# A change to a kernel

A Trainium2 kernel in raw Bass. Each change is traced through the code before it is run; then its result is given, and at the end why.

## The inputs

From the reference program:

~~~python
D_MODEL = 1024
BATCH = 1
SEQ = 512
DEPTH = 2
GRID_W = 64
CTX_LEN = 256
SSD_HEADS = 16
SSD_HEAD_DIM = 64
SSD_INNER = SSD_HEADS * SSD_HEAD_DIM
SSD_GROUPS = 2
SSD_STATE = 128
SSD_CONV = 5
SSD_CHUNK = 128
SSD_XBC = SSD_INNER + 2 * SSD_GROUPS * SSD_STATE
HG_HEADS = 8
HG_DK = 128
HG_DV = D_MODEL // HG_HEADS
HG_INNER_K = HG_HEADS * HG_DK
HG_INNER_V = HG_HEADS * HG_DV
HG_CHUNK = 64
IN_SIZES = (SSD_INNER, SSD_XBC, 2 * SSD_HEADS, HG_INNER_K, 2 * HG_INNER_K, HG_INNER_V, HG_INNER_V)
IN_TOTAL = sum(IN_SIZES)
MIX_OUT = SSD_INNER + HG_INNER_V
CONF_KERNEL = 31
D_FF = 2816
FFN_CONV = 3
N_EVEN = (DEPTH + 1) // 2
N_ODD = DEPTH // 2
ALPHA = (2 * DEPTH) ** 0.25
BETA = (8 * DEPTH) ** -0.25
EPS = 1e-5
F32 = jnp.float32
_first_inputs = first_inputs
_narrow_inputs = first_inputs
DEPTH_2 = 1
HEAD_DIM = 64
NSA_HEADS = 6
NSA_KV_HEADS = 2
NSA_GROUP = NSA_HEADS // NSA_KV_HEADS
RWKV_HEADS = 4
MOBA_HEADS = 6
D_NSA = NSA_HEADS * HEAD_DIM
CMP_LEN = 32
BIG = 1e9
def setup_inputs(seed=0):
    out = dict(first_inputs(seed))
    for name, value in second_inputs(seed + 1).items():
        if name != "x":
            out[name + "_2"] = value
    return out
def setup_inputs(seed=0):
    import zlib
    import numpy as np
    out = dict(_drawn_inputs(seed))
    spreads = {}
    factors = {'ssd_d': 8.0, 'nsa_cmp_pos_2': 2.858}
    for name, (base, spread) in spreads.items():
        noise = np.random.default_rng([zlib.crc32(name.encode()), seed]).standard_normal(out[name].shape)
        drawn = base * np.exp(spread * noise) if base else spread * noise
        out[name] = jnp.asarray(drawn.astype(out[name].dtype))
    for name, factor in factors.items():
        out[name] = (out[name] * factor).astype(out[name].dtype)
    return out
~~~

## The kernel

This version passes the check below. Parts that the changes do not touch are left out, as marked.

~~~python
from contextlib import ExitStack, contextmanager
import numpy as np
import concourse.bass as bass
from concourse import mybir
F32 = mybir.dt.float32
F32R = mybir.dt.float32r
U32 = mybir.dt.uint32
ALU = mybir.AluOpType
ACT = mybir.ActivationFunctionType
AX_X = mybir.AxisListType.X
P = 128
D = 1024
DT = D // P
SEQ = 512
# ... lines 15 to 19 left out
D_FF = 2816
# ... lines 21 to 23 left out
SSD_HEADS = 16
# ... lines 25 to 29 left out
SSD_K = 5
HG_HEADS = 8
MIX_AT = {}
at = 0
for part, size in (("z", SSD_IN), ("xbc", SSD_XBC), ("dt", 2 * SSD_HEADS), ("q", D), ("f", 2 * D), ("v", D), ("g", D)):
    MIX_AT[part] = at
    at += size
CONF_K = 31
CHUNK = 128
# ... lines 39 to 41 left out
NORM_EPS = 1e-6
# ... lines 43 to 47 left out
TT = SEQ // P
AT2 = {}
at = 0
for part, size in (("q", 384), ("kc", 128), ("vc", 128), ("ks", 128), ("vs", 128), ("kw", 128), ("vw", 128), ("gt", 18),
                   ("rw", 896), ("mq", 384), ("mk", 384), ("mv", 384)):
# ... lines 53 to 56 left out
ALWAYS = len(CONST)
# ... lines 58 to 72 left out
COL_AT = {}
at = 0
for name, (rows, length) in COLS.items():
# ... lines 76 to 104 left out
    for name, (rows, length) in COLS.items():
# ... lines 106 to 109 left out
LINE = 256
class Core:
    def __init__(self, nc, ctx):
        self.nc = nc
        self.stages = self.rooms = 0
        self.banks = [ctx.enter_context(nc.psum_tensor(f"bank{i}", [P, SEQ], F32)) for i in range(8)]
        self.const_sb = ctx.enter_context(nc.sbuf_tensor("const_sb", [P, ALWAYS, P], F32, align_bytes=LINE))
        self.some = {}
        self.cols_sb = ctx.enter_context(nc.sbuf_tensor("cols_sb", [P, N_COLS], F32))
        ctx.enter_context(nc.sbuf_tensor("arena", [P, ARENA // 4], F32, side="right", align_bytes=LINE))
# ... lines 120 to 131 left out
    def const(self, name):
        return self.const_sb[:, CONST_AT[name], :] if CONST_AT[name] < ALWAYS else self.some[name]
# ... lines 134 to 146 left out
    def col(self, name, tile, row=0):
# ... lines 148 to 150 left out
    def room(self, side=None, **shapes):
        self.rooms += 1
        n = self.rooms
        with ExitStack() as ctx:
            yield [ctx.enter_context(self.nc.sbuf_tensor(f"{name}_{n}", shape, F32, side=side, align_bytes=LINE)) for name, shape in shapes.items()]
# ... lines 156 to 169 left out
    def some_parts(self, **shapes):
        self.rooms += 1
        n = self.rooms
        with ExitStack() as ctx:
            yield [ctx.enter_context(self.nc.sbuf_tensor(f"{name}_{n}", shape, F32R, align_bytes=LINE)) for name, shape in shapes.items()]
    @contextmanager
    def stage(self, *names):
        self.stages += 1
        with self.nc.cleanup_on_exit():
            sems = [self.nc.alloc_semaphore(f"{n}_{self.stages}") for n in names]
# ... lines 180 to 189 left out
def three_passes(pe, bank, weights, acts, start, stop):
    pe.matmul(bank, weights[0], acts[0], start=start, stop=False)
    pe.matmul(bank, weights[0], acts[1], start=False, stop=False)
    return pe.matmul(bank, weights[1], acts[0], start=False, stop=stop)
def fill(pe, core, bank, count):
    for _ in range(count):
        pe.matmul(bank[:, :], core.const("ident"), core.const_sb[:, 0:TT, :].rearrange("p n q -> p (n q)"), start=True, stop=True)
def split_half(dve, slab, high, low, half, count, high_done, low_done):
    kt = slab.shape[1]
# ... lines 199 to 202 left out
def gemm(core, name, weights, acts, spans, out, tiles, unroll, bias=None, func=ACT.Identity, more=None,
         at=None, extra=(), dve_behind=None, act_behind=None, scale=lambda u: 1.0, also=()):
    kt = weights.shape[0] // P
# ... lines 206 to 212 left out
    at = at or (lambda tile: tile * P)
    with core.room(**{f"{name}_ring": [P, rings, kt, P]}) as (ring,), \
# ... lines 215 to 218 left out
        halves = [slice(0, kt // 2), slice(kt // 2, kt)]
        def bank(u, n):
            return core.banks[u * len(spans) + n][:, 0:spans[n][1]]
        def taken(k, n):
            start, size = spans[n]
            if isinstance(acts, list):
                source, at, start = acts[n], k, 0
            else:
                source, at = (more, k - DT) if more and k >= DT else (acts, k)
# ... lines 228 to 302 left out
def gemm_tokens(core, name, weights, acts, tiles, out, slabs, beside=None):
    w = weights if len(weights.shape) == 3 else weights.rearrange("(k p) f -> p k f", p=P)
    kt = w.shape[1]
# ... lines 306 to 308 left out
    def tokens(part, k, t):
        source, t = (sources[0], t) if t < TT else (sources[1], t - TT)
# ... lines 311 to 358 left out
class LayerFeed:
    def __init__(self, core, x, parts, form, scale, bias, func=ACT.Identity, stats=None):
        self.rstd, self.mean = stats or (core.banks[6][:, :], core.banks[7][:, :])
        self.x, self.parts, self.form, self.scale, self.bias, self.func = x, parts, form, scale, bias, func
    names = ["scaled", "centered", "formed", "fed_high", "fed"]
    take_at = {3: 0, 5: 1, 7: 2}
    def dve(self, dve, scaled, centered, formed, fed_high, fed, take_low=None):
        x, form = self.x, self.form
        def center(k):
# ... lines 368 to 389 left out
    def act(self, act, scaled, centered, formed, fed_high, fed, take_high=None):
        for k in range(DT):
# ... lines 392 to 394 left out
            act.activation(self.form[:, k % 2, :], self.x[:, k, :], self.func, scale=self.scale(k), bias=self.bias(k))\
               .then_inc(formed, 1)
            act.activation(self.parts[0][:, k, :], self.x[:, k, :], self.func, scale=self.scale(k), bias=self.bias(k))\
# ... lines 398 to 400 left out
class RootFeed:
    def __init__(self, core, x, parts, form, gain, rstd=None):
        self.rstd = core.banks[6][:, :] if rstd is None else rstd
        self.x, self.parts, self.form, self.gain = x, parts, form, gain
    names = ["formed", "fed_high", "fed"]
    def dve(self, dve, formed, fed_high, fed):
        def low(k):
            dve.wait_ge(fed_high, k + 1)
            dve.tensor_tensor(self.parts[1][:, k, :], self.form[:, k % 2, :], self.parts[0][:, k, :].bitcast(F32), ALU.subtract)\
# ... lines 410 to 422 left out
class PlainFeed:
# ... lines 424 to 426 left out
    def dve(self, dve, fed_high, fed):
        for k in range(DT):
            dve.wait_ge(fed_high, k + 1)
            dve.tensor_tensor(self.parts[1][:, k, :], self.x[:, k, :], self.parts[0][:, k, :].bitcast(F32), ALU.subtract).then_inc(fed, 1)
# ... lines 431 to 433 left out
def closing(core, name, weights, acts, x, gate=None, center=True, eps=EPS, ahead=0, nxt=None, source=None, feed=None, rest=None, sq=None, lead=None,
            slots=3):
    kt = weights.shape[0] // P
    w = weights.rearrange("(k p) f -> p k f", p=P)
    per = kt if kt <= 8 else kt // 2
    bounds, units, pieces, piece_of = [], [], [], {}
    for t in range(DT):
        first = min(max(ahead - t * kt, 0), kt)
        if first:
            bounds.append((t, 0, first, True))
        bounds += [(t, k0, min(k0 + per, kt), False) for k0 in range(first, kt, per)]
    if lead:
        bounds[1], bounds[2] = bounds[2], bounds[1]
    for t, k0, k1, prepared in bounds:
        if prepared:
            units.append((t, k0, k1, None))
        else:
            piece_of[len(pieces)] = len(units)
            units.append((t, k0, k1, len(pieces)))
            pieces.append((t, k0, k1))
    ends = {t: max(u for u, unit in enumerate(units) if unit[0] == t) for t in range(DT)}
    early = [u for u, unit in enumerate(units) if unit[3] is None]
# ... lines 456 to 462 stand in the diff
    names += lead.names if lead else []
    rows = {f"{name}_ring": [P, 2, per, P], f"{name}_shift": [P, SEQ], f"{name}_stat": [P, 7, TT], f"{name}_eps": [P, 1]}
    if sq is None:
        rows[f"{name}_sq"] = [P, 2, SEQ]
    with core.room(**rows) as (ring, shift, stat, eps_col, *own), \
# ... lines 468 to 475 stand in the diff
        feed_sems = extra[:len(feed.names)] if feed else []
        rest_sems = extra[len(feed_sems):] if rest else []
# ... lines 478 to 484 stand in the diff
                t, k0, k1 = pieces[n]
                if n >= 2 + ready:
                    sp.wait_ge(piece_low, n - 1 - ready)
                sp.dma_start(ring[:, n % 2, 0:k1 - k0], w[:, k0:k1, t * P:(t + 1) * P]).then_inc(piece_in[n % 2], 16)
            fetch(ready)
            fetch(ready + 1)
            if source is not None and not lead:
                sp.dma_start(x[:], source).then_inc(x_in, 16)
            for n in range(ready + 2, len(pieces)):
                fetch(n)
                if n == ready + 3 and lead:
                    sp.wait_ge(lead.fed_in(lead_sems), DT)
                    sp.dma_start(x[:], source).then_inc(x_in, 16)
                if n == ready + 3 and nxt is not None:
                    for slot in range(2):
                        sp.dma_start(core.pre_ring[:, slot], nxt[slot]).then_inc(next_in, 16)
        if lead:
            @block.gpsimd
            def _(pool):
                lead.pool(pool, lead_sems)
                pool.wait_ge(x_in, 16)
                for k in range(DT):
                    pool.tensor_scalar(x[:, k, :], x[:, k, :], ALPHA, None, ALU.mult).then_inc(x_ready, 1)
        @block.tensor
        def _(pe):
            def tile_bank(t):
                return core.banks[t % 4][:, :]
            def part(u, k):
                t, k0, k1, n = units[u]
                if n is None:
                    at = t * kt + k
                    return core.pre_high[:, at // DT, at % DT, :], core.pre_low[:, at // DT, at % DT, :]
                return high[n % slots][:, k - k0, :], low[n % slots][:, k - k0, :]
            def product(u, k):
                t = units[u][0]
# ... lines 520 to 547 stand in the diff
                for k in range(kt):
                    pe.wait_ge(feed_sems[-1], k + 1)
                    for u in range(2):
                        product(u, k)
                start = 2
            if lead:
                fill(pe, core, total, 2)
                for k in range(2 * DT):
                    lead.pe_beside(pe, k, lead_sems)
                    pe.wait_ge(lead.fed_in(lead_sems), k + 1)
                    for u in range(2):
                        if k == DT:
                            pe.wait_ge(piece_low, u + 1)
                        product(u + 2 * (k // DT), k)
                start = 4
            for t in range(DT):
                if t >= 4:
                    if center and t < 6:
                        pe.wait_ge(taken, t - 3)
                    else:
                        pe.wait_ge(r_done, t - 3)
# ... lines 569 to 595 stand in the diff
                t, k0, k1 = pieces[n]
                act.wait_ge(piece_in[n % 2], 16 * ((n - ready) // 2 + 1))
                if n >= slots:
                    act.wait_ge(used, piece_of[n - slots] + 1)
                act.activation(high[n % slots][:, 0:k1 - k0], ring[:, n % 2, 0:k1 - k0], ACT.Copy).then_inc(piece_high, 1)
            def square(k):
                act.wait_ge(r_done, k + 1)
                if k >= 2:
                    act.wait_ge(squares_up, max(k - 2, 1))
                act.activation(sq[:, k % 2, :], x[:, k, :], ACT.Square).then_inc(squared, 1)
            if feed and center:
# ... lines 607 to 613 left out
            elif not (feed and center):
                for n in range(slots):
                    take_high(n)
            if source is not None and not lead:
                act.wait_ge(x_in, 16)
                for k in range(DT):
                    act.activation(x[:, k, :], x[:, k, :], ACT.Identity, scale=ALPHA).then_inc(x_ready, 1)
            for u, (t, _, _, n) in enumerate(units):
                if n is not None and taken_first <= n + slots < len(pieces):
                    take_high(n + slots)
                if u == ends[t]:
                    if center and t == 1:
                        square(0)
                        square(1)
                    elif t < DT - 1 and not (center and t == 0):
                        square(t)
                    if t == 4 and nxt is not None:
                        act.wait_ge(next_in, 32)
                        if early:
                            act.wait_ge(used, early[-1] + 1)
                        for slot in range(2):
# ... lines 635 to 643 stand in the diff
                t, k0, k1 = pieces[n]
                dve.wait_ge(piece_high, n + 1 - ready)
                dve.tensor_tensor(low[n % slots][:, 0:k1 - k0], ring[:, n % 2, 0:k1 - k0],
                                  high[n % slots][:, 0:k1 - k0].bitcast(F32), ALU.subtract).then_inc(piece_low, 1)
            def subtract(k):
                if k < 2:
                    dve.wait_ge(taken, k + 1)
                dve.wait_ge(shift_done, 1)
                if source is not None:
                    dve.wait_ge(x_ready, k + 1)
                dve.tensor_tensor(x[:, k, :], x[:, k, :], shift[:, :], ALU.subtract).then_inc(r_done if k < 2 else shifted, 1)
            def take_residual(t):
                dve.wait_ge(used, ends[t] + 1)
                if source is not None:
                    dve.wait_ge(x_ready, t + 1)
                if center and t >= 2:
                    dve.wait_ge(shifted, t - 1)
                done = taken if center and t < 2 else r_done
                bank = core.banks[t % 4][:, :]
                if gate is None:
                    dve.tensor_tensor(x[:, t, :], bank, x[:, t, :], ALU.add).then_inc(done, 1)
# ... lines 665 to 670 stand in the diff
                first = k == 1
                if center:
                    dve.wait_ge(r_done, k + 1)
                    if not first:
                        dve.wait_ge(summed_up, k - 1)
                    dve.tensor_tensor(body[:, :], x[:, 0, :] if first else body[:, :], x[:, k, :], ALU.add).then_inc(summed_up, 1)
                dve.wait_ge(squared, k + 1)
                if not first:
                    dve.wait_ge(squares_up, k - 1)
                dve.tensor_tensor(body_sq[:, :], sq[:, 0, :] if first else body_sq[:, :], sq[:, k % 2, :], ALU.add)\
                   .then_inc(squares_up, 1)
            dve.memset(eps_col[:, :], eps).then_inc(eps_in, 1)
            if feed and center:
# ... lines 684 to 687 left out
                rest.dve(dve, take_low, *rest_sems)
            elif lead:
                lead.dve(dve, take_low, lead_sems)
            elif not (feed and center):
# ... lines 692 to 698 stand in the diff
                if u == ends[t]:
                    if center and t == 1:
                        dve.wait_ge(first_sum, 1)
                        dve.tensor_scalar(shift[:, :], total[:, :], 1.0 / P, None, ALU.mult).then_inc(shift_done, 1)
                        for k in range(3):
                            subtract(k)
                    elif center and 2 <= t < DT - 1:
                        subtract(t + 1)
                    if t < DT - 1:
                        add_up(t)
                    if t == 4 and nxt is not None:
                        for slot in range(2):
# ... lines 711 to 742 stand in the diff
        self.core, self.h, self.pad, self.acc, self.val, self.lit = core, h, pad, acc, val, lit
        self.taps, self.late, self.conv_w, self.conv_b, self.func = taps, late, conv_w, conv_b, func
    def pe_before(self, pe, t, value_in, tapped0, tapped1, active, products, high, low):
        if t == 3:
# ... lines 747 to 750 left out
    def act(self, act, take_high, value_in, tapped0, tapped1, active, products, high, low):
        act.activation(self.val[:, 1, :], self.core.banks[3][:, :], ACT.Identity).then_inc(value_in, 1)
        take_high(0)
        for j in range(2):
            if len(self.late[0] + self.late[1]):
                act.wait_ge((tapped0, tapped1)[j], len(self.late[0] + self.late[1]))
            act.activation(self.lit[:, j, :], self.acc[:, j, :], self.func, bias=self.conv_b(FT - 2 + j)).then_inc(active, 1)
# ... lines 758 to 762 left out
    def dve(self, dve, take_low, value_in, tapped0, tapped1, active, products, high, low):
        tapped = [tapped0, tapped1]
        done = 0
        for g, group in enumerate(self.late):
# ... lines 767 to 783 left out
        for j in range(2):
            dve.wait_ge(high, j + 1)
            dve.tensor_tensor(self.h[1][:, FT - 2 + j, :], self.lit[:, j, :], self.h[0][:, FT - 2 + j, :].bitcast(F32),
                              ALU.subtract).then_inc(low, 1)
# ... lines 788 to 794 left out
def glu_ffn(core, name, w_up, gate_at, value_at, w_down, make_feed, x, renew, width, interior, taps, middle, conv_w, conv_b, func,
# ... lines 796 to 802 left out
    with core.split_room(**{f"{name}_h": [P, FT, SEQ]}) as (h,), \
            core.room(**{f"{name}_pad": [P, 2, width], f"{name}_acc": [P, 2, SEQ], f"{name}_val": [P, 2, SEQ],
                         f"{name}_lit": [P, 2, SEQ]}) as (pad, acc, val, lit):
        with core.split_room(**{f"{name}_x": [P, DT, SEQ], f"{name}_w": [P, 2, DT, P]}) as (parts, (high, low)):
            feed = make_feed(parts, lit)
            names = ["slab_in0", "slab_in1", "high_done", "low_done", "tile_done", "banks_free", "bordered", "padded", "tapped0",
                     "tapped1", "active", "products", "h_high", "h_low", "slots_refilled", "next_in", "next_high"]
# ... lines 810 to 979 left out
def conformer_gate(core, w1, w2, x, renew, make_feed, conv):
    half = CONF_K // 2
# ... lines 982 to 996 left out
    with core.split_room(conf_x=[P, DT, SEQ], conf_w=[P, 2, DT, P]) as (parts, (high, low)), \
# ... lines 998 to 1000 left out
        with core.stage(*names, *feed.names) as (block, *sems):
# ... lines 1002 to 1007 left out
            total, squares = core.banks[6], core.banks[7]
# ... lines 1009 to 1076 left out
            def _(act):
# ... lines 1078 to 1082 left out
                def make_diag(j):
                    if j >= 2:
                        act.wait_ge(pe_tapped, j - 1)
                    for i, n in enumerate(theirs(j)):
                        done = act.activation(diag[:, j % 2, i, :], core.const("ident"), ACT.Copy,
                                              scale=core.col("conf_dw_w", j, n))
                    done.then_inc(diag_done, 1)
                def square(k):
                    act.wait_ge(r_done, k + 1)
                    if k >= 2:
                        act.wait_ge(summed, k - 1)
                    act.activation(sq[:, k % 2, :], conv[:, k, :], ACT.Square).then_inc(squared, 1)
# ... lines 1095 to 1100 left out
                for j in range(DT):
# ... lines 1102 to 1110 left out
                    act.activation(conv[:, j, :], pad[:, j % pads, half:half + SEQ], ACT.Identity,
                                   scale=core.col("conf_dw_w", j, half), bias=core.col("conf_dw_b", j)).then_inc(begun, 1)
# ... lines 1113 to 1133 left out
            def _(dve):
                count = [0]
# ... lines 1136 to 1148 left out
                def subtract(k):
# ... lines 1150 to 1204 left out
def second_entry(core, x, gain, bias):
    with core.room(se_sq=[P, 2, SEQ]) as (sq,):
        with core.stage("scaled", "centered", "formed_x", "squared", "summed", "var_done", "root_done") as (
# ... lines 1208 to 1223 left out
            def square(act, k):
                act.wait_ge(formed_x, k + 1)
                if k >= 2:
                    act.wait_ge(summed, k - 1)
                act.activation(sq[:, k % 2, :], x[:, k, :], ACT.Square).then_inc(squared, 1)
# ... lines 1229 to 1259 left out
def spread(ap, axis, count):
# ... lines 1261 to 1273 left out
class Modulation:
    def __init__(self, core, ada_w, mods, sources):
        self.core, self.mods, self.sources = core, mods, sources
# ... lines 1277 to 1281 left out
        s, part = n // 2, n % 2
        at = s % ADA_SLABS * ADA_W
        return self.w[s // ADA_SLABS][:, part * DT // 2:(part + 1) * DT // 2, at:at + ADA_W]
    def sums(self, pe, bank, slot, part, row, start, stop):
# ... lines 1286 to 1297 left out
    def bias(self, dve, bank, first, count):
# ... lines 1299 to 1312 left out
class Folds:
    names = ["scaled", "folded"]
    def __init__(self, core, mods):
        self.core, self.mods = core, mods
        self.gated_bias = core.in_arena("gated_bias", [P, DT], F32, ARENA - DT * 4)
    def pool(self, pool, scaled, folded):
        core, mods = self.core, self.mods
        for n, (layer, part) in enumerate(((0, 3), (1, 0), (1, 3))):
            shift, scale = [mods[layer][:, (part + e) * DT:(part + e + 1) * DT, 0] for e in range(2)]
            gain, bias = [core.cols_sb[:, COL_AT[name] + n:COL_AT[name] + 4 * DT:4] for name in ("post_ln_g", "post_ln_b")]
# ... lines 1323 to 1328 left out
        at = COL_AT["conf_b2"]
# ... lines 1330 to 1334 left out
def entry(core, w_in, w_dt, h, x, rows, xbc, dt_in, dt_w, ada):
    half = SSD_K // 2
# ... lines 1337 to 1345 left out
    with core.room(ctx_in=[P, DT, CTX], xbc_pad=[P, pads, LAT_PAD + CTX_PAD], xbc_ring=[P, 2, DT, P], ada_rows=[P, ADA_W],
# ... lines 1347 to 1351 left out
        piece_in, slab_in, x_in = [piece_in0, piece_in1, piece_in2], [slab_in0, slab_in1], [x_in0, x_in1]
        mods, ring, banks = ada.mods, ada.ring, core.banks
        sums_bank, turned_bank = banks[6], banks[7]
        def item(n):
            k, who = n % DT, n // DT
            src, size = ((x, SEQ), (ctx, CTX))[who]
            scale, shift = [mods[0][:, part * DT + k, who:who + 1] for part in (1, 0)]
# ... lines 1359 to 1444 left out
        def _(act):
# ... lines 1446 to 1472 left out
            for n in range(items):
                src, shape, parts, scale, shift = item(n)
# ... lines 1475 to 1510 left out
        def _(dve):
# ... lines 1512 to 1540 left out
            for n in range(items + 1):
                if n < items and n % 2 == 1:
                    src, shape, parts, scale, shift = item(n)
# ... lines 1544 to 1561 left out
def ssd_prepare(core, h, dt_w, rows, xbc, x_tok, b_tok, dt, a, left, faded, grown):
    tiles, heads, banks = TOK // P, 2 * SSD_HEADS, core.banks
# ... lines 1564 to 1567 left out
    with core.room(dt_rows=[heads, TOK], a_exp=[P, heads], soft=[P, tiles, heads]) as (by_head, a_exp, soft), \
# ... lines 1569 to 1572 left out
        sums = banks[1]
        here = lambda n: sums[:, n:n + heads * tiles].rearrange("p (d t h) -> p d t h", d=2, t=tiles)
        total = sums[:, heads * tiles:2 * heads * tiles].rearrange("p (t d h) -> p d t h", t=tiles, d=2)
        @block.tensor
        def _(pe):
# ... lines 1578 to 1599 left out
            half = tiles * SSD_HEADS
# ... lines 1601 to 1651 left out
def ssd_scan(core, ada, xbc, x_tok, b_tok, dt, a, share, faded, grown, y):
    banks = core.banks
# ... lines 1654 to 1661 left out
    with core.room(ssd_e=[P, 2, 4, P], ssd_fore=[P, 2, 4, P], ssd_back=[P, 2, 4, P],
# ... lines 1663 to 1668 left out
        piece_in, input_done, made, state_faded, taken = (
            [piece_in0, piece_in1], [input0, input1], [made0, made1], [faded0, faded1], [taken0, taken1])
# ... lines 1671 to 1693 left out
        def _(pool):
# ... lines 1695 to 1701 left out
            def scale(p):
# ... lines 1703 to 1725 left out
        def _(pe):
# ... lines 1727 to 1760 left out
            for i, (d, c) in enumerate(STEPS):
# ... lines 1762 to 1765 left out
                target = (off_bank, y_bank)[d]
# ... lines 1767 to 1909 left out
    with core.room(xbc=[P, XBC_T, TOK], dt_in=[P, DT, 2 * SSD_HEADS]) as (xbc, dt_in), \
# ... lines 1911 to 1918 left out
HALF_HEADS = HG_HEADS // 2
FLAT = HALF_HEADS * CHUNK
SMALL = 32
# ... lines 1922 to 1928 left out
    units = [(d, tile, g) for d, tile in ((1, lat + 1), (0, lat), (1, lat), (0, lat + 1), (1, lat - 1), (1, lat - 2), (1, lat - 3))
             for g in range(2)]
    last = len(units) - 1
# ... lines 1932 to 1935 left out
    banks = [core.banks[n] for n in (0, 2, 3, 4, 6, 7)]
    gates_here = GatesInStates()
    gate = core.in_arena("gate_first", [P, 2, SEQ], F32, 24 * 1024)
# ... lines 1939 to 1946 left out
        gates_here.use(stream, gate, sems=gate_sems, **gates_here.ends)
        decay, key, run, kt, fade = (f0, f1), (k0, k1), (r0, r1), (kt0, kt1), (fade0, fade1)
# ... lines 1949 to 2057 left out
        self.core, self.x, self.y, self.gates, self.mix = core, x, y, gates, mix
# ... lines 2059 to 2063 left out
        self.banks = [core.banks[1], core.banks[5]]
    @contextmanager
    def room(self):
        part = [P, self.per_half, P]
        with self.core.room(gate_ring=[P, 2, *part[1:]]) as (self.ring,), \
# ... lines 2069 to 2073 left out
        self.stream, self.core, self.gate = stream, stream.core, gate
        self.halves, self.first_half, self.first_unit = range(*prepared), prepared[0], multiplied[0]
        self.first_used, self.evicted, self.gated = multiplied[0] // stream.per_half, evicted[0], gated[0]
        slab_in0, slab_in1, self.high_done, self.low_done, self.used, self.gate_done, self.y_gated = sems
# ... lines 2078 to 2116 left out
        target = self.gate[:, s % 2, :] if s < DT else stream.gates[:, s - DT, :]
# ... lines 2118 to 2123 left out
    ends = dict(prepared=(0, 9), multiplied=(0, 28), evicted=(0, 2), gated=(0, 2))
# ... lines 2125 to 2147 left out
    ends = dict(prepared=(9, 32), multiplied=(28, 128), evicted=(2, 16), gated=(2, 8))
# ... lines 2149 to 2159 left out
        self.o_bank, self.counts, self.o_taken, self.o = o_bank, o_bank[1], o_taken, o
# ... lines 2161 to 2165 left out
        last = len(order) - 1
# ... lines 2167 to 2180 left out
        for e, at in self.square_at.items():
# ... lines 2182 to 2212 left out
        for h, at in self.high_at.items():
            if at == i:
                self.take_high(act, h)
        for s, at in self.evict_at.items():
            if at == i:
                self.evict(act, s)
        for e, at in self.square_at.items():
# ... lines 2220 to 2244 left out
        for h, at in self.low_at.items():
# ... lines 2246 to 2285 left out
    both = [core.in_arena(f"gkk{g}", [P, HALF_HEADS, CHUNK], F32, 6 * size + g * size // 2) for g in range(2)]
# ... lines 2287 to 2292 left out
        kt = weave
# ... lines 2294 to 2297 left out
        gates.use(stream, gate, sems=gate_sems[:len(GatePart.names)], **gates.ends)
# ... lines 2299 to 2533 left out
    with core.room(v=[P, lat, D]) as (v,), ExitStack() as kept:
# ... lines 2535 to 2551 left out
        with core.room(hg_first=state, **{f"hg_second{c}": state for c in range(lat)}) as (first, *second), stream.room(), \
# ... lines 2553 to 2562 left out
        self.core, self.y, self.o, self.gates, self.form, self.o_sq = core, y, o, gates, form, o_sq
        self.parts = (y_parts, o_parts)
        self.ready = [[part[:, n] for part in mix] for n in range(2)]
# ... lines 2566 to 2570 left out
    def counts(self):
        return self.core.banks[3]
# ... lines 2573 to 2578 left out
        _, inverted, o_squared, o_counted, _, o_spread, _, formed, _, _ = sems
# ... lines 2580 to 2598 left out
        root_done, _, o_squared, _, var_done, _, _, formed, fed_high, _ = sems
# ... lines 2600 to 2614 left out
        root_done, inverted, _, o_counted, var_done, o_spread, o_gated, formed, fed_high, fed = sems
        core = self.core
# ... lines 2617 to 2649 left out
    with core.room(o_hg=wide, br_var=[P, (SSD_G + DT) * TT]) as (o, var):
        with h.until_here() as parts:
            gates, mix, gates_at = gla(core, w_in, w_out, parts, h_ctx, o, const, ada, y, var)
        with core.some_parts(y_high=wide) as (y_high,), core.kept_room(gates_at, o_gates_place=wide, mix_place=wide), \
# ... lines 2654 to 2671 left out
        self.core, self.out, self.parts = core, out, parts
        self.state, self.x, self.sa, self.sq = state, x, sa, sq
        self.o = mix[:, 3:5, :]
        bank = core.banks[7]
# ... lines 2676 to 2685 left out
        c, part = q // 3, q % 3
# ... lines 2687 to 2701 left out
        c, part = q // 3, q % 3
# ... lines 2703 to 2735 left out
        c, part = q // 3, q % 3
# ... lines 2737 to 2759 left out
        core, o = self.core, self.o
# ... lines 2761 to 2768 left out
    banks = core.banks
    pairs = [(n, branch) for n, (_, _, _, branches) in enumerate(tiles) for branch in branches]
    ends = {p: n for p, (n, _) in enumerate(pairs) if p + 1 == len(pairs) or pairs[p + 1][0] != n}
    units = [(p, t, e) for p in range(len(pairs)) for t in QUERY_ORDER for e in range(2)]
# ... lines 2773 to 2776 left out
    with core.room(att_sq=[P, 2, SEQ], att_p=[P, depth, SEQ], att_pt=[P, 2, 2, TT, SEQ], att_top=[P, n_u], att_sum=[P, n_u],
                   att_root=[P, 2 * TT * (n_t + 2)]) as (sq, prob, prob_t, top, total, root), \
# ... lines 2779 to 2842 left out
            def count(n_tile):
                pe.wait_ge(squared, n_tile + 1)
                for t in range(TT):
                    at = 2 * (TT * n_tile + t)
                    mm = pe.matmul(banks[7][:, at:at + 2], sq[:, n_tile % 2, t * P:(t + 1) * P], core.const("head_ones")[:, ::HD],
                                   start=True, stop=True)
                mm.then_inc(counted, 1)
# ... lines 2850 to 2901 left out
            def square(n_tile):
                act.wait_ge(lifted, n_tile + 1)
                if n_tile >= 2:
                    act.wait_ge(counted, n_tile - 1)
                act.activation(sq[:, n_tile % 2, :], mix[:, tiles[n_tile][0], :], ACT.Square).then_inc(squared, 1)
# ... lines 2907 to 2944 left out
            dve.tensor_copy(ident[:, :], core.const("ident")).then_inc(masks_in, 1)
# ... lines 2946 to 2995 left out
SLOTS = 3
# ... lines 2997 to 3009 left out
        self.m, self.gate, self.bonus, self.b_out, self.a_in, self.fade = m, gate, bonus, b_out, a_in, fade
# ... lines 3011 to 3099 left out
            def part(s, k):
                if s < PREPARED:
                    return [core.pre_high[:, s, k, :], core.pre_low[:, s, k, :]]
                return [high[:, slot(s), k, :], low[:, slot(s), k, :]]
# ... lines 3104 to 3624 left out
def model(nc, x, ctx, const, cols, rows, lora, pos, ada_w, mix_w_dt, mix_w_in, mix_w_out, conf_w1, conf_w2, ffn_w_up, ffn_w_down,
          w_in_2, cmp_w1, cmp_w2, w_out_2, ffn_w_in_2, ffn_w_out_2, out):
    features = lambda a: a.rearrange("(k p) t -> p k t", p=P)
    with ExitStack() as stack:
        core = Core(nc, stack)
        mods = [stack.enter_context(nc.sbuf_tensor(f"mods{layer}", [P, 6 * DT, 2], F32)) for layer in range(DEPTH)]
# ... lines 3631 to 3715 left out
~~~

## The check

Each version is built for the chip and then run in the instruction-level simulator with its race detector on. The run must end, and the outputs must be finite and agree with the reference within bounds. A version can fail by a data race, a semaphore race, a deadlock, NaN or inf, wrong values, a read of memory that it has not written, or a refusal by the build. The simulator fills memory that was never written with NaN and refuses most reads of bytes that still belong to an earlier tile.

## Change 1, to the kernel above

~~~diff
--- before.py
+++ after.py
@@ -456,7 +456,7 @@
     ready = len(lead.ready) if lead else 0
     taken_first = ready + len(lead.take_at) if lead else slots
     names = ["piece_in0", "piece_in1", "piece_high", "piece_low", "used", "taken", "r_done", "squared", "first_sum", "shift_done",
-             "shifted", "body_sums", "last_sums", "counted", "var_done", "root_done", "inverted", "eps_in", "x_in",
+             "shifted", "half_used", "last_done", "last_squared", "body_counted", "squares_counted", "counted", "var_done", "root_done", "inverted", "eps_in", "x_in",
              "x_ready", "next_in", "next_high", "summed_up", "squares_up"]
     names += feed.names if feed else []
     names += rest.names if rest else []
@@ -468,8 +468,8 @@
             core.split_room(**{f"{name}_w": [P, slots - ready, per, P]}) as (own_w,), core.stage(*names) as (block, *sems):
         high, low = [[w_ready[n] for w_ready in (lead.ready if lead else ())] + [own_w[n][:, i] for i in range(slots - ready)]
                      for n in range(2)]
-        (piece_in0, piece_in1, piece_high, piece_low, used, taken, r_done, squared, first_sum, shift_done, shifted, body_sums,
-         last_sums, counted, var_done, root_done, inverted, eps_in, x_in, x_ready, next_in, next_high, summed_up,
+        (piece_in0, piece_in1, piece_high, piece_low, used, taken, r_done, squared, first_sum, shift_done, shifted, half_used,
+         last_done, last_squared, body_counted, squares_counted, counted, var_done, root_done, inverted, eps_in, x_in, x_ready, next_in, next_high, summed_up,
          squares_up, *extra) = sems
         piece_in = [piece_in0, piece_in1]
         sq = own[0] if own else sq
@@ -478,7 +478,9 @@
         lead_sems = extra[len(feed_sems):] if lead else []
         total, sums = core.banks[4], core.banks[5]
         body, body_sq = core.mean, core.rstd
-        kinds = (0, 1) if center else (1,)
+        last = DT - 1
+        halves = [slice(0, SEQ // 2), slice(SEQ // 2, SEQ)]
+        blocks = [slice(0, TT // 2), slice(TT // 2, TT)]
         @block.sync
         def _(sp):
             def fetch(n):
@@ -520,28 +522,30 @@
                 mm = three_passes(pe, tile_bank(t), part(u, k), acts(k), k == 0, k == kt - 1)
                 if k == units[u][2] - 1:
                     mm.then_inc(used, 1)
-            def count(bank, source, column):
-                for b in range(TT):
-                    mm = pe.matmul(bank[:, column + b:column + b + 1], source[:, b * P:(b + 1) * P], core.const("ones")[:, 0:1],
+            def product_half(u, k, half):
+                cols = halves[half]
+                return three_passes(pe, tile_bank(last)[:, cols], part(u, k), [p[:, cols] for p in acts(k)], k == 0, k == kt - 1)
+            def count(source, row, half):
+                for b in range(TT)[blocks[half]]:
+                    mm = pe.matmul(sums[:, row * TT + b:row * TT + b + 1], source[:, b * P:(b + 1) * P], core.const("ones")[:, 0:1],
                                    start=True, stop=True)
                 return mm
-            def count_body():
+            def count_half(half):
                 if center:
-                    pe.wait_ge(summed_up, DT - 2)
-                    count(sums, body, 0)
-                pe.wait_ge(squares_up, DT - 2)
-                count(sums, body_sq, TT).then_inc(body_sums, 1)
-            def count_last():
+                    pe.wait_ge(summed_up, DT - 1 + half)
+                    count(body, 0, half).then_inc(body_counted, 1)
+                pe.wait_ge(squares_up, DT - 1 + half)
+                count(body_sq, 1, half).then_inc(squares_counted, 1)
+            def spread_tokens(row, target, half):
+                for b in range(TT)[blocks[half]]:
+                    pe.matmul(target[:, b * P:(b + 1) * P], stat[:, row, b:b + 1].broadcast_to([P, P]), core.const("ident"),
+                              start=True, stop=True)
+            def spread_half(half):
+                pe.wait_ge(inverted, (2 if center else 1) * half + 1)
+                spread_tokens(4, core.banks[6], half)
                 if center:
-                    pe.wait_ge(r_done, DT)
-                    count(total, x[:, DT - 1, :], 0)
-                pe.wait_ge(squared, DT)
-                count(total, sq[:, (DT - 1) % 2, :], TT).then_inc(last_sums, 1)
-            def spread_tokens(row, target):
-                for b in range(TT):
-                    mm = pe.matmul(target[:, b * P:(b + 1) * P], stat[:, row, b:b + 1].broadcast_to([P, P]), core.const("ident"),
-                                   start=True, stop=True)
-                return mm
+                    pe.wait_ge(inverted, 2 * half + 2)
+                    spread_tokens(5, core.banks[7], half)
             start = 0
             if feed:
                 fill(pe, core, total, 2)
@@ -569,27 +573,34 @@
                 if rest:
                     rest.pe_before(pe, t, *rest_sems)
                 for u, (tile, k0, k1, n) in enumerate(units):
-                    if tile != t or u < start:
+                    if tile != t or tile == last or u < start:
                         continue
                     if n is not None:
                         pe.wait_ge(piece_low, n + 1 - ready)
                     for k in range(k0, k1):
                         if rest and t == 0:
                             rest.pe_ready(pe, k, *rest_sems)
-                        if t == DT - 1 and k == kt - 3:
-                            count_body()
                         product(u, k)
                 if center and t == (2 if feed else 1):
                     pe.wait_ge(taken, 1)
                     pe.matmul(total[:, :], core.const("ones"), x[:, 0, :], start=True, stop=True).then_inc(first_sum, 1)
-            fill(pe, core, core.banks[6], 1)
-            count_last()
-            fill(pe, core, core.banks[6], 1)
-            pe.wait_ge(inverted, 1)
-            spread_tokens(4, core.banks[6])
-            if center:
-                pe.wait_ge(inverted, 2)
-                spread_tokens(5, core.banks[7])
+            for half in range(2):
+                for u, (tile, k0, k1, n) in enumerate(units):
+                    if tile != last:
+                        continue
+                    if half == 0:
+                        pe.wait_ge(piece_low, n + 1 - ready)
+                    for k in range(k0, k1):
+                        if half == 1 and k == 5:
+                            count_half(0)
+                        mm = product_half(u, k, half)
+                mm.then_inc(half_used, 1)
+            spread_half(0)
+            pe.matmul(total[:, 0:2 * P], core.const("ident"), core.const_sb[:, 0:2, :].rearrange("p n q -> p (n q)"), start=True,
+                      stop=True)
+            count_half(1)
+            fill(pe, core, total, 1)
+            spread_half(1)
         @block.scalar
         def _(act):
             def take_high(n):
@@ -635,9 +646,22 @@
                             act.activation(core.pre_high[:, slot], core.pre_ring[:, slot], ACT.Copy).then_inc(next_high, 1)
             act.wait_ge(eps_in, 1)
             act.activation(stat[:, 6, 0:1], eps_col[:, 0:1], ACT.Sqrt)
-            square(DT - 1)
-            act.wait_ge(var_done, 1)
-            act.activation(stat[:, 3, :], stat[:, 3, :], ACT.Sqrt, bias=eps_col[:, 0:1]).then_inc(root_done, 1)
+            def square_half(half):
+                act.wait_ge(last_done, half + 1)
+                act.wait_ge(squares_up, last - 2)
+                act.activation(sq[:, last % 2, halves[half]], x[:, last, halves[half]], ACT.Square).then_inc(last_squared, 1)
+            def root(half):
+                at = blocks[half]
+                if center:
+                    act.wait_ge(var_done, half + 1)
+                    spread = stat[:, 3, at]
+                else:
+                    act.wait_ge(squares_counted, half + 1)
+                    spread = sums[:, TT:2 * TT][:, at]
+                act.activation(stat[:, 3, at], spread, ACT.Sqrt, bias=eps_col[:, 0:1], scale=1.0 / D).then_inc(root_done, 1)
+            for half in range(2):
+                square_half(half)
+                root(half)
         @block.vector
         def _(dve):
             def take_low(n):
@@ -665,6 +689,43 @@
                 else:
                     dve.scalar_tensor_tensor(out=x[:, t, :], in0=bank, scalar=gate(t), in1=x[:, t, :], op0=ALU.mult, op1=ALU.add)\
                        .then_inc(done, 1)
+            def take_last(half):
+                cols = halves[half]
+                dve.wait_ge(half_used, half + 1)
+                if source is not None:
+                    dve.wait_ge(x_ready, DT)
+                if center:
+                    dve.wait_ge(shifted, last - 1)
+                bank = core.banks[last % 4][:, cols]
+                if gate is None:
+                    dve.tensor_tensor(x[:, last, cols], bank, x[:, last, cols], ALU.add).then_inc(last_done, 1)
+                else:
+                    dve.scalar_tensor_tensor(out=x[:, last, cols], in0=bank, scalar=gate(last), in1=x[:, last, cols], op0=ALU.mult,
+                                             op1=ALU.add).then_inc(last_done, 1)
+                if center:
+                    dve.wait_ge(last_done, half + 1)
+                    dve.wait_ge(summed_up, DT - 2)
+                    dve.tensor_tensor(body[:, cols], body[:, cols], x[:, last, cols], ALU.add).then_inc(summed_up, 1)
+                dve.wait_ge(last_squared, half + 1)
+                dve.wait_ge(squares_up, DT - 2)
+                dve.tensor_tensor(body_sq[:, cols], body_sq[:, cols], sq[:, last % 2, cols], ALU.add).then_inc(squares_up, 1)
+            def invert(half):
+                at = blocks[half]
+                if center:
+                    dve.wait_ge(body_counted, half + 1)
+                    dve.tensor_copy(stat[:, 0, at], sums[:, 0:TT][:, at]).then_inc(counted, 1)
+                    dve.wait_ge(counted, 2 * half + 1)
+                    dve.scalar_tensor_tensor(out=stat[:, 2, at], in0=stat[:, 0, at], scalar=1.0 / D, in1=stat[:, 0, at],
+                                             op0=ALU.mult, op1=ALU.mult).then_inc(counted, 1)
+                    dve.wait_ge(counted, 2 * half + 2)
+                    dve.wait_ge(squares_counted, half + 1)
+                    dve.tensor_tensor(stat[:, 3, at], sums[:, TT:2 * TT][:, at], stat[:, 2, at], ALU.subtract).then_inc(var_done, 1)
+                dve.wait_ge(root_done, half + 1)
+                dve.reciprocal(stat[:, 4, at], stat[:, 3, at]).then_inc(inverted, 1)
+                if center:
+                    dve.wait_ge(inverted, 2 * half + 1)
+                    dve.scalar_tensor_tensor(out=stat[:, 5, at], in0=stat[:, 0, at], scalar=-1.0 / D, in1=stat[:, 4, at], op0=ALU.mult,
+                                             op1=ALU.mult).then_inc(inverted, 1)
             def add_up(k):
                 if k == 0:
                     return
@@ -692,7 +753,7 @@
                 for n in range(slots):
                     take_low(n)
             for u, (t, _, _, n) in enumerate(units):
-                if u == ends[t]:
+                if u == ends[t] and t < last:
                     take_residual(t)
                 if n is not None and taken_first <= n + slots < len(pieces):
                     take_low(n + slots)
@@ -711,32 +772,9 @@
                             dve.wait_ge(next_high, slot + 1)
                             dve.tensor_tensor(core.pre_low[:, slot], core.pre_ring[:, slot],
                                               core.pre_high[:, slot].bitcast(F32), ALU.subtract)
-            def stats(row, rows=1):
-                return stat[:, row:row + rows, :]
-            def counts(bank):
-                return bank[:, kinds[0] * TT:2 * TT].rearrange("p (r b) -> p r b", b=TT)
-            dve.wait_ge(body_sums, 1)
-            dve.tensor_copy(stats(kinds[0], len(kinds)), counts(sums)).then_inc(counted, 1)
-            dve.wait_ge(counted, 1)
-            dve.wait_ge(last_sums, 1)
-            dve.tensor_tensor(stats(kinds[0], len(kinds)), stats(kinds[0], len(kinds)), counts(total), ALU.add)\
-               .then_inc(counted, 1)
-            dve.wait_ge(counted, 2)
-            if center:
-                dve.scalar_tensor_tensor(out=stats(2), in0=stats(0), scalar=1.0 / D, in1=stats(0), op0=ALU.mult, op1=ALU.mult)\
-                   .then_inc(counted, 1)
-                dve.wait_ge(counted, 3)
-                dve.tensor_tensor(stats(3), stats(1), stats(2), ALU.subtract).then_inc(counted, 1)
-                dve.wait_ge(counted, 4)
-                dve.tensor_scalar(stats(3), stats(3), 1.0 / D, None, ALU.mult).then_inc(var_done, 1)
-            else:
-                dve.tensor_scalar(stats(3), stats(1), 1.0 / D, None, ALU.mult).then_inc(var_done, 1)
-            dve.wait_ge(root_done, 1)
-            dve.reciprocal(stats(4), stats(3)).then_inc(inverted, 1)
-            if center:
-                dve.wait_ge(inverted, 1)
-                dve.scalar_tensor_tensor(out=stats(5), in0=stats(0), scalar=-1.0 / D, in1=stats(4), op0=ALU.mult, op1=ALU.mult)\
-                   .then_inc(inverted, 1)
+            for half in range(2):
+                take_last(half)
+                invert(half)
 class LastPair:
     names = ["value_in", "late_tapped0", "late_tapped1", "late_active", "late_products", "late_high", "late_low"]
     def __init__(self, core, h, pad, acc, val, lit, taps, late, conv_w, conv_b, func):
~~~

### Trace

**1. Hunks in order.**
- Names: `body_sums` and `last_sums` go; `half_used`, `last_done`, `last_squared`, `body_counted` and `squares_counted` come (a net of three more semaphores). The unpacking follows the same order.
- `kinds` goes. `last` = 7, `halves` = columns 0:256 and 256:512, `blocks` = 0:2 and 2:4.
- PE helpers: `product_half` writes a column half of bank 7 % 4 = 3. `count` writes `sums` (bank 5), columns 0..3 for row 0 and 4..7 for row 1. `spread_half` writes banks 6 and 7.
- PE main loop skips tile 7, which then runs as two halves with `count_half(0)` inside the second. Fills go to `total` (bank 4).
- ACT: `square_half` and `root`, with scale 1/D.
- DVE: `take_last` and `invert`; `take_residual` is called only for t < 7; the old statistics tail is removed.

**2. Removed waits.** PE's `r_done, DT` and `squared, DT`, DVE's `body_sums` and `last_sums`, and `take_residual(7)` with its `used` wait all go. The bank-reuse wait at t = 7 stays in the t loop. With `center` it is `r_done, 4`: subtract(0) and subtract(1) give 2, tiles 2 and 3 give 4. So tile 3's reader of bank 3 has completed before tile 7 is written. Without `center`, tiles 0..3 give the same 4.

**3. Weights in the second half.** Does a slot get refilled between the halves? With kt = 22, tile 7 has two pieces, and a refill of slot n % slots waits `used` on piece n - slots. With 15 pieces and slots 3, the largest n is 14 and needs piece 11, in tile 6. Tile 7's products no longer raise `used`, and no refill needs them. `n` is not None in tile 7 for the prepared amounts that two pre slots can hold. The `start` skip covers tiles 0 and 1 only.

**4. Counts of the running sums.** `add_up(k)` for k = 1..6 takes `summed_up` and `squares_up` to 6 each. `take_last(0)` makes 7 and `take_last(1)` makes 8. `count_half(half)` waits 7 + half, so both are reachable. `shifted` rises for subtract(2) to subtract(7), which is 6, and `take_last` waits `last - 1` = 6. `square_half` waits `squares_up, 5`: slot `sq[:, 1]` last held square 5, which `add_up(5)` read on its way to 5. That write is ordered.

**5. Circular wait?**
- PE finishes half 0 and raises `half_used` to 1, runs half 1 to k = 5, then waits `summed_up` 7 and `squares_up` 7.
- DVE needs only `half_used` 1 for `take_last(0)`, raises `last_done`, and waits `last_squared` 1. ACT needs `last_done` 1.
- DVE `invert(0)` needs `body_counted` 1 and `squares_counted` 1; PE gives both at k = 5. `var_done` 1 frees ACT `root(0)`, `root_done` 1 frees the reciprocal, and `inverted` reaches 1 then 2.
- PE finishes half 1, raises `half_used` to 2, and spreads at `inverted` 1 and 2. Second trip: 3 and 4 with `center`, and 2 without.

The chain advances; no deadlock.

**6. Arithmetic.** `stat 3` = sumsq - sum²/D, then Sqrt(x/D + eps), equals the old form. `stat 5` = -(sum/D) · rstd. Each same-engine chain waits on `counted` 2·half + 1 and + 2 or on `inverted`. The one-column counts cover tokens b·128 onward, which match `halves`: blocks 0 and 1 lie in columns 0:256. Values agree.

**7. Written bits.** Half 1 opens with `start=True` at k = 0 in bank 3 and clears bits over the bank. Half 0's group was already complete, and the Trainium skill's PSUM page says that only bits are cleared, not data. Counts into bank 5 between half-1 products leave bank 3's bits alone. The old sums are intact.

**8. Bank 4 fills.** `total` was last read by DVE for `shift`. `shift_done` precedes every subtract and hence `summed_up` 7, which PE has awaited before `pe.matmul(total[:, 0:2 * P], ...)`. Ordered.

**9. Bank 3 across the halves.** Who keeps DVE out of bank 3 while half 1 is written? `mm.then_inc(half_used, 1)` fires after half 0, and PE goes straight on with `product_half(u, 0, 1)` into `tile_bank(last)[:, 256:512]`. PE has no wait before k = 5: `piece_low` is awaited only for half 0. DVE, released by `dve.wait_ge(half_used, half + 1)`, reads `core.banks[last % 4][:, 0:256]`, the same bank over all 128 partitions. Fifteen products of 256 columns run before the k = 5 wait, alongside a 256-column DVE read. The bytes are disjoint. The Trainium skill's PSUM page nevertheless says that a TensorE write and a VectorE read in one bank and quadrant collide even at disjoint columns, raise `PSUM_COLLISION`, and mostly give the reader wrong data. No semaphore separates them. Before the change, DVE read bank 3 only after the whole tile was complete, with no later product entering it.

**10. Bank 5 with `center`.** `count(body, 0, half).then_inc(body_counted, 1)` is followed on PE by `squares_up, 7 + half`, which DVE has raised before it enters `invert`. PE can therefore write columns 4 and 5 of `sums` while DVE's `tensor_copy(stat[:, 0, at], sums[:, 0:TT][:, at])` reads columns 0 and 1. This is a second unordered pair in one bank. The removed code used `sums` and `total`, two banks, for its two counts. Without `center`, ACT reads bank 5 only after `squares_counted`, and PE's next write there follows `inverted`, so that path is ordered.

**11. Legality.** `range(TT)[blocks[half]]` is a valid range slice. Each matmul stays in one bank, DVE inputs name one PSUM operand each, and ACT may read PSUM. SBUF columns of `body`, `body_sq` and `sq` are disjoint between halves where PE and DVE overlap.

**12. Weighing.** Waits, counts, values and space hold. The fault left is the shared bank: step 9 overlaps in every call of `closing`, and step 10 in centered calls. A checker that orders PSUM accesses by bank reports a race at step 9 first; one that compares only bytes would let the version through. The forecast is a PSUM bank conflict, with real doubt about how coarsely banks are tracked.

Verdict before the run: it fails with a data race (chance of passing: 36 in 100).

### Result

The version failed with a data race.

~~~text
PsumBankConflict: PSUM bank conflict (core 0): DVE READ(bank3) and the earlier PE WRITE(bank3) both use PSUM bank 3, partitions 0-31, and nothing orders them: the earlier instruction is PE instruction #4727 and engine DVE is only synchronized with PE instructions through #4712.
Prior Instruction I-8497 :  PE Matmult out=[dt.float32@bank3_set+256:[[512, 128], [1, 256]]] in=[dt.float32r@y_high_28_set+2304:[[4096, 128], [1, 256]], dt.float32r@mix_out_w_low_33_set+512:[[2048, 128], [1, 128]]] start_tensor_calc=False stop_tensor_calc=False tile_size=(128, 128) tile_position=(0, 0) 
Current Instruction I-8852 : DVE TensorScalarPtr wait:S[shifted_10]>=6 out=[dt.float32@x_sb_1_set+3584:[[4096, 128], [1, 256]]] in=[dt.float32@bank3_set:[[512, 128], [1, 256]], dt.float32@mods0_set+46:[[96, 128], [1, 1]], dt.float32@x_sb_1_set+3584:[[4096, 128], [1, 256]]] op0=AluOpType.mult reverse0=False op1=AluOpType.add reverse1=False apply_transpose=False is_tensor_scalar_addr=False is_scalar_tensor_tensor=True is_tensor_tensor_scan=False negate_second_output=False  update:S[last_done_10]++1
~~~

## Trying a fix

Step 9 found it: PE #4727 is half 1's last product at k = 4, fifteen past #4712; DVE's `shifted_10` wait precedes its half-0 read of `bank3`. Half 1 needs another bank, not a stall. Step 10's bank-5 pair is mended too.

~~~diff
--- before.py
+++ after.py
@@ -525,5 +525,6 @@
             def product_half(u, k, half):
                 cols = halves[half]
-                return three_passes(pe, tile_bank(last)[:, cols], part(u, k), [p[:, cols] for p in acts(k)], k == 0, k == kt - 1)
+                target = (tile_bank(last), total)[half][:, cols]
+                return three_passes(pe, target, part(u, k), [p[:, cols] for p in acts(k)], k == 0, k == kt - 1)
             def count(source, row, half):
                 for b in range(TT)[blocks[half]]:
@@ -597,5 +598,5 @@
                 mm.then_inc(half_used, 1)
             spread_half(0)
-            pe.matmul(total[:, 0:2 * P], core.const("ident"), core.const_sb[:, 0:2, :].rearrange("p n q -> p (n q)"), start=True,
+            pe.matmul(tile_bank(last)[:, 0:2 * P], core.const("ident"), core.const_sb[:, 0:2, :].rearrange("p n q -> p (n q)"), start=True,
                       stop=True)
             count_half(1)
@@ -697,5 +698,5 @@
                 if center:
                     dve.wait_ge(shifted, last - 1)
-                bank = core.banks[last % 4][:, cols]
+                bank = (core.banks[last % 4], total)[half][:, cols]
                 if gate is None:
                     dve.tensor_tensor(x[:, last, cols], bank, x[:, last, cols], ALU.add).then_inc(last_done, 1)
@@ -714,4 +715,5 @@
                 if center:
                     dve.wait_ge(body_counted, half + 1)
+                    dve.wait_ge(squares_counted, half + 1)
                     dve.tensor_copy(stat[:, 0, at], sums[:, 0:TT][:, at]).then_inc(counted, 1)
                     dve.wait_ge(counted, 2 * half + 1)
@@ -719,5 +721,4 @@
                                              op0=ALU.mult, op1=ALU.mult).then_inc(counted, 1)
                     dve.wait_ge(counted, 2 * half + 2)
-                    dve.wait_ge(squares_counted, half + 1)
                     dve.tensor_tensor(stat[:, 3, at], sums[:, TT:2 * TT][:, at], stat[:, 2, at], ALU.subtract).then_inc(var_done, 1)
                 dve.wait_ge(root_done, half + 1)
~~~

Half 1 goes to bank 4, whose `shift` read precedes the `r_done` 4 that PE awaits. The short filler moves to bank 3, read before `squares_up` 7; the later fill of `total` follows `squares_up` 8. DVE reads bank 5 only after both counts, which PE raises without needing `counted`, so no cycle arises. The risk is a use of bank 4 in left-out feed or `rest` lines, likely finished by tile 7. Chance of passing: 86 in 100.

The patched version passed the check.

The run confirms that the whole patched version passes; it was not run on a chip. The patch cures the fault: half 1 gets bank 4 and still overlaps DVE's half-0 read. In centered calls DVE's copy of the sums now waits for both counts, which orders step 10's pair; no run tested that hunk alone. Another place was a PE wait for `last_done` 1 before half 1, at the cost of the overlap. Whether left-out feed, `lead` or `rest` lines use bank 4 cannot be read from the printed code; the passing run reported no conflict there.

## Why change 1 failed

The deciding rule is bank order: a TensorE write and a VectorE read of one bank and quadrant need a semaphore between them even at disjoint columns, as the Trainium skill's PSUM page states. Before the change, `take_residual(7)` waited `used` for the whole tile, and no later product entered its bank. On a chip (not run), overlapping accesses give `PSUM_COLLISION` and mostly wrong data for the reader, so harm is expected.

The trace in hindsight. The forecast was right, and step 9 decided it. The doubt in step 12 about how coarsely banks are tracked is settled for this pair: disjoint columns of one bank were refused. Step 10's second fault also holds by the code for centered calls, but the failing run stopped before showing it. The patched version lacks it, because DVE now awaits `squares_counted` before it copies the sums.

To carry over. When a PSUM tile is split into column halves so that VectorE or ScalarE drains one while TensorE computes the other, check that the halves lie in different banks and that the second bank's earlier accesses by other engines are awaited; disjoint columns of one bank do not separate the engines.
